# A change to a kernel

A Trainium2 kernel in raw Bass. Each change is traced through the code before it is run; then its result is given, and at the end why.

## The inputs

From the reference program:

~~~python
D_MODEL = 2048
BATCH = 1
SEQ = 256
DEPTH = 1
SB_HEADS = 8
SB_HEAD_DIM = 128
SB_WIDTH = SB_HEADS * SB_HEAD_DIM
MLA_HEADS = 8
MLA_NOPE_DIM = 128
MLA_ROPE_DIM = 64
MLA_V_DIM = 128
MLA_Q_RANK = 512
MLA_KV_RANK = 256
MLA_WIDTH = MLA_HEADS * MLA_V_DIM
MLA_QK_DIM = MLA_NOPE_DIM + MLA_ROPE_DIM
MIX_WIDTH = SB_WIDTH + MLA_WIDTH
ROPE_THETA = 10000.0
Q_BLOCK = 128
IN_PROJ_WIDTH = 3 * SB_WIDTH + MLA_Q_RANK + MLA_KV_RANK + MLA_ROPE_DIM
IN_SPLITS = [SB_WIDTH, 2 * SB_WIDTH, 3 * SB_WIDTH, 3 * SB_WIDTH + MLA_Q_RANK,
             3 * SB_WIDTH + MLA_Q_RANK + MLA_KV_RANK]
PEER_HEADS = 8
PEER_N_KEYS = 128
PEER_N_EXPERTS = PEER_N_KEYS * PEER_N_KEYS
PEER_QUERY_DIM = 256
PEER_HALF = PEER_QUERY_DIM // 2
PEER_TOPK = 16
PEER_CHUNK = 128
NORM_EPS = 1e-6
kernel_name = "hymba_sba_mla_peer_adaln_block"
_drawn_inputs = setup_inputs
def setup_inputs(seed: int = 0) -> dict:
    key = jax.random.key(seed)
    ks = jax.random.split(key, 24)
    f32 = jnp.float32
    D = D_MODEL
    def nrm(k, shape, scale):
        return jax.random.normal(k, shape, f32) * scale
    def gain(k, shape):
        return 1.0 + 0.02 * jax.random.normal(k, shape, f32)
    offset = jax.random.randint(ks[2], (BATCH, 1), 0, 1024, dtype=jnp.int32)
    positions = (offset + jnp.arange(SEQ, dtype=jnp.int32)[None, :]).astype(jnp.int32)
    return {
        "x": nrm(ks[0], (BATCH, SEQ, D), 1.0),
        "c": nrm(ks[1], (BATCH, D), 1.0),
        "positions": positions,
        "w_ada": nrm(ks[3], (DEPTH, D, 6 * D), D ** -0.5),
        "b_ada": nrm(ks[4], (DEPTH, 6 * D), 0.02),
        "norm1_g": gain(ks[5], (DEPTH, D)),
        "w_in": nrm(ks[6], (DEPTH, D, IN_PROJ_WIDTH), D ** -0.5),
        "mla_q_norm_g": gain(ks[7], (DEPTH, MLA_Q_RANK)),
        "w_uq": nrm(ks[8], (DEPTH, MLA_Q_RANK, MLA_HEADS * MLA_QK_DIM), MLA_Q_RANK ** -0.5),
        "mla_kv_norm_g": gain(ks[9], (DEPTH, MLA_KV_RANK)),
        "w_ukv": nrm(ks[10], (DEPTH, MLA_KV_RANK, MLA_HEADS * (MLA_NOPE_DIM + MLA_V_DIM)), MLA_KV_RANK ** -0.5),
        "out_norm_sba_g": gain(ks[11], (DEPTH, SB_WIDTH)),
        "out_norm_mla_g": gain(ks[12], (DEPTH, MLA_WIDTH)),
        "w_o": nrm(ks[13], (DEPTH, MIX_WIDTH, D), MIX_WIDTH ** -0.5),
        "norm2_g": gain(ks[14], (DEPTH, D)),
        "w_peer_q": nrm(ks[15], (DEPTH, D, PEER_HEADS * PEER_QUERY_DIM), D ** -0.5),
        "peer_keys1": nrm(ks[16], (DEPTH, PEER_HEADS, PEER_N_KEYS, PEER_HALF), PEER_HALF ** -0.5),
        "peer_keys2": nrm(ks[17], (DEPTH, PEER_HEADS, PEER_N_KEYS, PEER_HALF), PEER_HALF ** -0.5),
        "peer_u": nrm(ks[18], (DEPTH, PEER_N_EXPERTS, D), D ** -0.5),
        "peer_v": nrm(ks[19], (DEPTH, PEER_N_EXPERTS, D), PEER_HEADS ** -0.5),
        "final_norm_g": gain(ks[20], (D,)),
    }
def setup_inputs(seed=0):
    import zlib
    import numpy as np
    out = dict(_drawn_inputs(seed))
    spreads = {}
    factors = {'norm1_g': 3.943,
     'mla_q_norm_g': 8.0,
     'mla_kv_norm_g': 4.349,
     'out_norm_sba_g': 14.246,
     'out_norm_mla_g': 14.623,
     'norm2_g': 10.403,
     'final_norm_g': 8.47}
    for name, (base, spread) in spreads.items():
        noise = np.random.default_rng([zlib.crc32(name.encode()), seed]).standard_normal(out[name].shape)
        drawn = base * np.exp(spread * noise) if base else spread * noise
        out[name] = __import__('jax').numpy.asarray(drawn.astype(out[name].dtype))
    for name, factor in factors.items():
        out[name] = (out[name] * factor).astype(out[name].dtype)
    return out
~~~

## The kernel

This version passes the check below. Parts that the changes do not touch are left out, as marked.

~~~python
import math
from contextlib import ExitStack
import numpy as np
import concourse.bass as bass
from concourse import mybir
ALU = mybir.AluOpType
ACT = mybir.ActivationFunctionType
AX = mybir.AxisListType
F32 = mybir.dt.float32
F32R = mybir.dt.float32r
I32 = mybir.dt.int32
U32 = mybir.dt.uint32
P = 128
D = 2048
KC = D // P
T = 256
TT = T // P
H = 8
# ... lines 19 to 26 left out
QP = P // 4
KB = 1024
def build(nc, x, c, positions, w_ada, b_ada, norm1_g, w_in, mla_q_norm_g, w_uq, mla_kv_norm_g,
          w_ukv, out_norm_sba_g, out_norm_mla_g, w_o, norm2_g, w_peer_q, peer_keys1, peer_keys2,
          peer_u, peer_v, final_norm_g, out):
    ctx = ExitStack()
    nc_sem = lambda name: ctx.enter_context(nc.semaphore(name))
    BASE = 16512
    A, B, C, E = BASE, BASE + 128 * KB, BASE + 172 * KB, BASE + 196 * KB
# ... lines 36 to 43 left out
    ring = [at(f"ring{s}", A + 32 * KB * s, [P, 32 * KB // 4]) for s in range(3)]
# ... lines 45 to 83 left out
    acc4 = at("acc4", B + 40 * KB, [P, 2, 512])
# ... lines 85 to 138 left out
    filled = [nc_sem(f"bank{b}_filled") for b in range(8)]
    emptied = [nc_sem(f"bank{b}_emptied") for b in range(8)]
# ... lines 141 to 153 left out
    def full(eng, name):
        b, o = unit[name]
        eng.wait_ge(filled[b], o + 1)
# ... lines 157 to 159 left out
    def copied(eng, name):
        b, o = unit[name]
        eng.wait_ge(emptied[b], o + 1)
    class Steps:
        def __init__(self, name):
            self.sem, self.n = nc_sem(name), 0
# ... lines 166 to 169 left out
        def wait(self, eng, n=None):
            eng.wait_ge(self.sem, self.n if n is None else n)
    vec_steps, act_steps, pool_steps = Steps("vector_steps"), Steps("scalar_steps"), Steps("gpsimd_steps")
    ada_view = w_ada[0].rearrange("(kc p) n -> p kc n", p=P)
    ring_loaded = [nc_sem(f"ring{s}_loaded") for s in range(3)]
    ring_loads = [[], [], []]
    ring_read = [[], [], []]
    item = {}
    ada_summed = nc_sem("ada_summed")
    ada_columns = nc_sem("ada_columns")
    def plan_load(name, slot, read_by, pieces=1):
        item[name] = (slot, len(ring_loads[slot]))
        ring_loads[slot].append((ring_loads[slot] or [0])[-1] + pieces)
        ring_read[slot].append(read_by)
    def load(eng, name, *pieces):
        slot, n = item[name]
        if n:
            eng.wait_ge(*ring_read[slot][n - 1])
        for dst, src in pieces:
            eng.dma_start(dst, src).then_inc(ring_loaded[slot], 16)
    def loaded(eng, name):
        slot, n = item[name]
        eng.wait_ge(ring_loaded[slot], 16 * ring_loads[slot][n])
        return ring[slot]
    def unit_read(name):
        return (filled[unit[name][0]], unit[name][1] + 1)
    KH = KC // 2
    HALVED = 8
    ada_part_loaded = [nc_sem(f"ada_part{a}_loaded") for a in range(2)]
    ada_half_summed = nc_sem("ada_half_summed")
    def ada_load(eng, k):
        slot = item[f"ada{k}"][0]
        load(eng, f"ada{k}", (ring[slot][:, :].rearrange("p (kc n) -> p kc n", kc=KC),
                              ada_view[:, :, 512 * k:512 * k + 512]))
    def ada_load_parts(eng, k, first=False, parts=(0, 1)):
        for a in parts:
            if not first:
                eng.wait_ge(*((ada_half_summed, k - HALVED), (ada_summed, k))[a])
            eng.dma_start(ring[2][:, 4096 * a:4096 * a + 4096].rearrange("p (kc n) -> p kc n", kc=KH),
                          ada_view[:, KH * a:KH * a + KH, 512 * k:512 * k + 512]).then_inc(ada_part_loaded[a], 16)
    def ada_sum(k, acc=acc, chunks=range(KC)):
        dve = nc.vector
        a = acc[:, k % 2, :]
        if k < HALVED:
            w = loaded(dve, f"ada{k}")[:, :].rearrange("p (kc n) -> p kc n", kc=KC)
        else:
            w = ring[2][:, :].rearrange("p (kc n) -> p kc n", kc=KC)
        if k >= 2 and 0 in chunks:
            dve.wait_ge(ada_columns, k - 1)
        for kc in chunks:
            if k >= HALVED and kc % KH == 0:
                dve.wait_ge(ada_part_loaded[kc // KH], 16 * (k - HALVED + 1))
            if kc == 0:
                ins = nc.vector.tensor_scalar(a, w[:, 0, :], cact[:, 0:1], None, ALU.mult)
            else:
                ins = nc.vector.scalar_tensor_tensor(out=a, in0=w[:, kc, :], scalar=cact[:, kc:kc + 1],
                                                     in1=a, op0=ALU.mult, op1=ALU.add)
            if k >= HALVED and kc == KH - 1:
                ins.then_inc(ada_half_summed, 1)
                dve.wait_ge(ada_half_summed, k - HALVED + 1)
            elif kc < KC - 1:
                vec_steps.add(ins)
                vec_steps.wait(dve)
        if kc == KC - 1:
            ins.then_inc(ada_summed, 1)
    def ada_cols(k, acc=acc):
        pe = nc.tensor
        pe.wait_ge(ada_summed, k + 1)
        for b in range(4):
            ins = nc.tensor.matmul(ps[:, 7, 4 * k + b:4 * k + b + 1], acc[:, k % 2, P * b:P * b + P],
                                   ones[:, 0:1], start=True, stop=True)
        ins.then_inc(ada_columns, 1)
    ada_bias = nc_sem("ada_bias_added")
    def ada_finish(part, count):
        nc.vector.wait_ge(ada_columns, 4 * (part + count))
# ... lines 245 to 252 left out
    win_view = w_in[0].rearrange("(kc p) n -> p kc n", p=P)
    def load_group(eng, name, view, col, width, kc):
        slot = item[name][0]
        load(eng, name, (ring[slot][:, 0:kc * width].rearrange("p (kc n) -> p kc n", kc=kc),
                         view[:, :, col:col + width]))
    const_ready, vec_loaded, x_loaded, pos_loaded = map(nc_sem, ("const_ready", "vec_loaded", "x_loaded", "pos_loaded"))
    silu_exp, silu_ready, mod1_ready, row_var, row_std, row_rstd = map(
        nc_sem, ("silu_exp", "silu_ready", "mod1_ready", "row_var", "row_std", "row_rstd"))
# ... lines 261 to 280 left out
    for n in range(4):
        plan_load(f"w_o{n}", n % 2, unit_read(f"w{n}_1"))
# ... lines 283 to 288 left out
    with nc.Block() as block:
        @block.sync
        def _(sp):
# ... lines 292 to 298 left out
            load_group(sp, name, win_view, col, width, KC)
# ... lines 300 to 330 left out
        def _(pe):
# ... lines 332 to 335 left out
            for k in range(8):
                ada_cols(k)
# ... lines 338 to 354 left out
        def _(dve):
# ... lines 356 to 366 left out
            for k in range(8):
                ada_sum(k)
                if k == 2:
                    dve.wait_ge(row_var, 1)
                    nc.vector.tensor_scalar(st[:, 2:4], st[:, 0:2], 1.0 / D, EPS, ALU.mult, ALU.add).then_inc(row_var, 1)
                    dve.wait_ge(row_std, 1)
                    nc.vector.reciprocal(st[:, 2:4], st[:, 2:4]).then_inc(row_rstd, 1)
            ada_finish(0, 2)
            dve.wait_ge(ada_bias, 1)
            nc.vector.scalar_tensor_tensor(out=a1c[:, :], in0=modc[:, SC1:SC1 + KC], scalar=1.0,
                                           in1=vcA[:, 0:KC], op0=ALU.add, op1=ALU.mult).then_inc(mod1_ready, 1)
    lat_ms, lat_var, lat_std, lat_rstd, lat_normed, kpad_ready, trig_arg, trig_ready, qpe_ready = map(
        nc_sem, ("lat_ms", "lat_var", "lat_std", "lat_rstd", "lat_normed", "kpad_ready", "trig_arg", "trig_ready", "qpe_ready"))
    wuq_view = w_uq[0].rearrange("(kc p) n -> p kc n", p=P)
    wukv_view = w_ukv[0].rearrange("(kc p) n -> p kc n", p=P)
    wo_view = w_o[0].rearrange("(kc p) n -> p kc n", p=P)
    wpq_view = w_peer_q[0].rearrange("(a b i) n -> a i b n", a=4, i=QP)
    def load_wpq(eng, n):
        w = ring[item[f"w_pq{n}"][0]][:, :].rearrange("p (b n) -> p b n", b=KC)
        load(eng, f"w_pq{n}", *((w[QP * a:QP * a + QP], wpq_view[a, :, :, 512 * n:512 * n + 512]) for a in range(4)))
    def group(eng, name, width, kc):
        return loaded(eng, name)[:, 0:kc * width].rearrange("p (kc n) -> p kc n", kc=kc)
    def contract(pe, name, half, lhs, rhs, kc):
        for k in range(kc):
            ins = nc.tensor.matmul(half, lhs(k), rhs(k), start=(k == 0), stop=(k == kc - 1))
        return ins
    with nc.Block() as block:
        @block.sync
        def _(sp):
            for name, col, width in IN_ITEMS[1:]:
                load_group(sp, name, win_view, col, width, KC)
            load_group(sp, "w_uq", wuq_view, 0, H * 192, QR // P)
            load_group(sp, "w_ukv", wukv_view, 0, 2 * n_in, KVR // P)
        @block.gpsimd
        def _(pool):
            for k in range(8, 16):
                ada_load_parts(pool, k, first=(k == 8))
        @block.tensor
        def _(pe):
            for u in range(8):
                bank = take(pe, f"hT{u}")
                for k in range(2):
                    for t in range(TT):
                        ins = nc.tensor.transpose(bank[:, T * k + P * t:T * k + P * t + P],
                                                  xs[:, t, P * (2 * u + k):P * (2 * u + k) + P], ident[:, :])
                fill(ins, f"hT{u}")
            for u in range(8):
                copied(pe, f"hT{u}")
            ada_next = [8]
            for name, _, width in IN_ITEMS:
                w = group(pe, name, width, KC)
                for i in range(2):
                    bank = take(pe, f"{name}_{i}")
                    if name[0] in "cv":
                        ins = contract(pe, name, bank[:, 0:width], lambda k: hT[:, k, P * i:P * i + P],
                                       lambda k: w[:, k, :], KC)
                    else:
                        for b in range(2):
                            ins = contract(pe, name, bank[:, T * b:T * b + T],
                                           lambda k: w[:, k, P * (2 * i + b):P * (2 * i + b) + P],
                                           lambda k: hT[:, k, :], KC)
                    fill(ins, f"{name}_{i}")
                if name != "cq":
                    ada_cols(ada_next[0])
                    ada_next[0] += 1
            ada_cols(15)
# ... lines 433 to 462 left out
            wr = w.rearrange("p kc (h n) -> p kc h n", h=H)
# ... lines 464 to 476 left out
            wr = w.rearrange("p kc (h n) -> p kc h n", h=H)
# ... lines 478 to 552 left out
        def _(dve):
# ... lines 554 to 588 left out
            ada_sum(8)
            ada_sum(9)
# ... lines 591 to 610 left out
            for k in range(10, 16):
                ada_sum(k)
# ... lines 613 to 617 left out
                r1, r2 = (rt[:, k, :].rearrange("p (h n) -> p h n", h=H) for k in range(2))
                v.add(nc.vector.tensor_tensor(r1, bank[:, :, 0:HALF], cs, ALU.mult))
                step(nc.vector.tensor_tensor(r2, bank[:, :, HALF:ROPE], sn, ALU.mult))
                step(nc.vector.tensor_tensor(q[:, :, 0:HALF], r1, r2, ALU.subtract))
                v.add(nc.vector.tensor_tensor(r1, bank[:, :, HALF:ROPE], cs, ALU.mult))
                ins = nc.vector.tensor_tensor(r2, bank[:, :, 0:HALF], sn, ALU.mult)
                empty(ins, f"qpe{t}")
                copied(dve, f"qpe{t}")
                nc.vector.tensor_tensor(q[:, :, HALF:ROPE], r1, r2, ALU.add).then_inc(qpe_ready, 1)
                dve.wait_ge(qpe_ready, t + 1)
            ada_finish(2, 2)
    JOBS = 2 * H
    neg_abs, log_term, decay_ready, log_weight, weight_exp, weights_ready = map(
        nc_sem, ("neg_abs", "log_term", "decay_ready", "log_weight", "weight_exp", "weights_ready"))
    row_max, row_exp, probs_ready, squares_ready, squares_summed, x2_loaded = map(
        nc_sem, ("row_max", "row_exp", "probs_ready", "squares_ready", "squares_summed", "x2_loaded"))
    SCALED, DECAY, WEIGHT = 0, 1, 2
    PROB, PROBT = 0, 1
    def diagonals(ap):
        return ap.rearrange("p (b n) -> p b n", n=P)[:, 0:3:2, :]
    def steps(k, *stages):
        return [(s, k - lag) for lag, s in stages if 0 <= k - lag < JOBS]
    with nc.Block() as block:
        @block.sync
        def _(sp):
            for n in range(2):
                load_group(sp, f"w_o{n}", wo_view, 512 * n, 512, KC)
            full(sp, "z14")
# ... lines 646 to 652 stand in the diff
                h, bank = j // 2, take(pe, f"z{j}")
                if j % 2 == 0:
                    nc.tensor.matmul(bank[:, 0:T], sbk[:, h, 0:P], sbq[:, h, :], start=True, stop=True)
                    ins = nc.tensor.matmul(bank[:, T:T + P], sbk[:, h, P:T], sbq[:, h, P:T], start=True, stop=True)
                else:
                    for i in range(TT):
                        o = bank[:, P * i:P * i + P * (i + 1)]
                        nc.tensor.matmul(o, qnT[:, h, P * i:P * i + P], knT[:, h, 0:P * (i + 1)], start=True, stop=False)
                        ins = nc.tensor.matmul(o, qpeT[:, h // 2, P * i:P * i + P], kpeT[:, h % 2, 0:P * (i + 1)],
                                               start=False, stop=True)
                fill(ins, f"z{j}")
            def middle(j):
                k, bank = (j // 2) % 2, take(pe, f"r{j}")
                if j % 2 == 0:
                    pe.wait_ge(decay_ready, j // 2 + 1)
                    d = za[k][:, DECAY, :]
                    nc.tensor.matmul(bank[:, 0:T], tri[:, :], d[:, 0:T], start=True, stop=False)
                    nc.tensor.matmul(bank[:, P:T], ones[:, :], d[:, T:T + P], start=False, stop=True)
                    ins = nc.tensor.matmul(bank[:, T:T + P], tri[:, :], d[:, T:T + P], start=True, stop=True)
                else:
                    pe.wait_ge(probs_ready, j // 2 + 1)
                    for b in range(3):
                        ins = nc.tensor.transpose(bank[:, P * b:P * b + P], ma[k][:, PROB, P * b:P * b + P], ident[:, :])
                fill(ins, f"r{j}")
            def values(j):
                h, k = j // 2, (j // 2) % 2
                if j % 2 == 0:
                    pe.wait_ge(weights_ready, h + 1)
                    w, val = za[k][:, WEIGHT, :], sbv
                else:
                    copied(pe, f"r{j}")
                    w, val = ma[k][:, PROBT, :], vm
                bank = take(pe, f"o{j}")
                nc.tensor.matmul(bank[:, 0:T], val[:, 0, P * h:P * h + P], w[:, 0:T], start=True, stop=False)
                fill(nc.tensor.matmul(bank[:, P:T], val[:, 1, P * h:P * h + P], w[:, T:T + P], start=False, stop=True),
                     f"o{j}")
            def squares(j):
                pe.wait_ge(squares_ready, j + 1)
                nc.tensor.matmul(ps[:, 6 - j % 2, 0:T], ones[:, :], sq[:, j % 2, :], start=(j < 2),
                                 stop=(j >= JOBS - 2)).then_inc(squares_summed, 1)
            for b in (5, 6):
                pe.wait_ge(emptied[b], used[b])
# ... lines 695 to 700 stand in the diff
                if j % 2 == 0:
                    b = full(act, f"z{j}")
                    empty(nc.scalar.activation(za[(j // 2) % 2][:, SCALED, :], b[:, 0:384], ACT.Copy, scale=SB_SCALE), f"z{j}")
            def first(j):
                h, k = j // 2, (j // 2) % 2
                if j % 2 == 0:
                    w = za[k][:, WEIGHT, :]
                    act.wait_ge(neg_abs, h + 1)
                    act_steps.add(nc.scalar.activation(w, w, ACT.Exp))
                    act_steps.wait(act)
                    nc.scalar.activation(w, w, ACT.Ln, bias=1.0).then_inc(log_term, 1)
                else:
                    act.wait_ge(row_max, h + 1)
                    for i in range(TT):
                        s = ma[k][:, PROB, P * i:P * i + P * (i + 1)]
                        ins = nc.scalar.activation(s, s, ACT.Exp, bias=mxd[:, k, 2 + i:3 + i], scale=MLA_SCALE,
                                                   accum_out=mxd[:, k, 4 + i:5 + i])
                    ins.then_inc(row_exp, 1)
            def second(j):
                h, k = j // 2, (j // 2) % 2
                if j % 2 == 0:
                    w = za[k][:, WEIGHT, :]
                    act.wait_ge(log_weight, h + 1)
                    nc.scalar.activation(w, w, ACT.Exp).then_inc(weight_exp, 1)
                else:
                    b = full(act, f"r{j}")
                    empty(nc.scalar.copy(ma[k][:, PROBT, :], b[:, 0:384]), f"r{j}")
# ... lines 728 to 736 left out
            for k in range(JOBS + 5):
# ... lines 738 to 740 left out
        def _(dve):
# ... lines 742 to 769 left out
                    dve.wait_ge(log_term, h + 1)
                    step(nc.vector.scalar_tensor_tensor(out=d, in0=za[k][:, SCALED, :], scalar=0.0,
                                                        in1=za[k][:, WEIGHT, :], op0=ALU.max, op1=ALU.add))
                    nc.vector.tensor_tensor(diagonals(d), diagonals(d), mask_sb[:, :].unsqueeze(1).broadcast_to([P, 2, P]),
                                            ALU.mult).then_inc(decay_ready, 1)
            def second(j):
                h, k = j // 2, (j // 2) % 2
                if j % 2 == 0:
                    w = za[k][:, WEIGHT, :]
                    b = full(dve, f"r{j}")
                    empty(nc.vector.scalar_tensor_tensor(out=w, in0=b[:, 0:384], scalar=-1.0, in1=za[k][:, SCALED, :],
                                                         op0=ALU.mult, op1=ALU.add), f"r{j}")
                    copied(dve, f"r{j}")
                    nc.vector.tensor_scalar(w, w, 0.0, None, ALU.min).then_inc(log_weight, 1)
                else:
                    dve.wait_ge(row_exp, h + 1)
                    step(nc.vector.reciprocal(mxd[:, k, 6:8], mxd[:, k, 4:6]))
                    for i in range(TT):
                        s = ma[k][:, PROB, P * i:P * i + P * (i + 1)]
                        ins = nc.vector.tensor_scalar(s, s, mxd[:, k, 6 + i:7 + i], None, ALU.mult)
                    ins.then_inc(probs_ready, 1)
            def masked(j):
                h, k = j // 2, (j // 2) % 2
                if j % 2 == 0:
                    w = za[k][:, WEIGHT, :]
                    dve.wait_ge(weight_exp, h + 1)
                    nc.vector.tensor_tensor(diagonals(w), diagonals(w), mask_sb[:, :].unsqueeze(1).broadcast_to([P, 2, P]),
                                            ALU.mult).then_inc(weights_ready, 1)
# ... lines 798 to 803 stand in the diff
        nc_sem, ("mix_high", "mix_low", "weights_high", "weights_low_by_vector", "weights_low_by_gpsimd", "weights_high_read"))
    x2_stored, h2_high, a2_ready, sh2_ready, keys_loaded = map(
# ... lines 806 to 811 stand in the diff
            self.slot = item[name][0]
            self.high = high[self.c % len(high)]
            self.depth = len(high)
# ... lines 815 to 821 stand in the diff
            nc.scalar.copy(self.high[:, :], self.whole).then_inc(made, 1)
        def low_count(self, by_vec, by_pool):
            return (by_vec, self.c // 4 + 1) if self.k % 4 == 0 else (by_pool, 3 * (self.c // 4) + self.k % 4)
        def make_low(self, eng, ops, high_made, done):
            eng.wait_ge(high_made, self.c + 1)
            ops.tensor_tensor(self.low, self.whole, self.high[:, :].bitcast(F32), ALU.subtract).then_inc(done, 1)
    def quartered(rows, t):
        return rows[:, t, :].rearrange("p (b a i) -> p a b i", a=4, i=QP)
    def in_quarters(rows, t):
        return rows[:, t, :].rearrange("p (a b i) -> p a b i", a=4, i=QP)
    def h2_evict(eng, u):
        bank = full(eng, f"h2T{u}")
        for k in range(2):
            ch = 2 * u + k
            if eng is nc.scalar:
                ins = nc.scalar.activation(h2T[:, ch, :], bank[:, T * k:T * k + T], ACT.Identity,
                                           bias=sh2q[:, ch:ch + 1], scale=a2q[:, ch:ch + 1])
            else:
                ins = nc.vector.tensor_scalar(h2T[:, ch, :], bank[:, T * k:T * k + T], a2q[:, ch:ch + 1],
                                              sh2q[:, ch:ch + 1], ALU.mult, ALU.add)
        empty(ins, f"h2T{u}")
# ... lines 843 to 852 stand in the diff
        @block.gpsimd
        def _(pool):
            for a in range(4):
                for r in range(4):
                    ins = nc.gpsimd.tensor_copy(quarter(sh2q, a, r), modc[QP * r:QP * r + QP, SH2 + 4 * a:SH2 + 4 * a + 4])
            ins.then_inc(sh2_ready, 1)
            pool.wait_ge(sh2_ready, 1)
            for n in range(4):
# ... lines 861 to 870 stand in the diff
                bank = take(pe, f"gb{g}")
                for q in range(4):
                    col = modc[:, G1 + 4 * g + q:G1 + 4 * g + q + 1]
                    ins = nc.tensor.matmul(bank[:, P * q:P * q + P], col.broadcast_to([P, P]), ident[:, :], start=True, stop=True)
                fill(ins, f"gb{g}")
            for n in range(4):
                banks = [take(pe, f"w{n}_{t}") for t in range(TT)]
                for k in range(KC):
                    w = Chunk(f"w_o{n}", n, k, wo_high)
                    if n == 0:
                        pe.wait_ge(mix_low, k + 1)
                    pe.wait_ge(*w.low_count(w_low_vec, w_low_pool))
                    for t in range(TT):
                        tokens = slice(P * t, P * t + P)
                        nc.tensor.matmul(banks[t], mix_high_part[:, k, tokens], w.high[:, :], start=(k == 0), stop=False)
                        ins = nc.tensor.matmul(banks[t], mix_low_part[:, k, tokens], w.high[:, :], start=False, stop=False)
                    ins.then_inc(w_high_read, 1)
                    for t in range(TT):
# ... lines 889 to 897 stand in the diff
                bank = take(pe, f"h2T{u}")
                for k in range(2):
                    for t in range(TT):
                        ins = nc.tensor.transpose(bank[:, T * k + P * t:T * k + P * t + P],
                                                  xs2[:, t, P * (2 * u + k):P * (2 * u + k) + P], ident[:, :])
                fill(ins, f"h2T{u}")
        @block.scalar
        def _(act):
            for g in range(4):
                b = full(act, f"gb{g}")
                empty(nc.scalar.copy(g1b[:, 512 * g:512 * g + 512], b), f"gb{g}")
            act.wait_ge(grp_var, 2)
            nc.scalar.activation(rs_g[:, :, :], rs_g[:, :, :], ACT.Sqrt).then_inc(grp_std, 1)
            def square(m):
                n, t = m // 2, m % 2
                act.wait_ge(x2_part, m + 1)
                if m:
                    act.wait_ge(x2_squared, m)
                nc.scalar.activation(junk2[:, :], x2[:, t, 512 * n:512 * n + 512], ACT.Square,
                                     accum_out=st[:, 8 + 4 * t + n:9 + 4 * t + n]).then_inc(x2_squared, 1)
            for n in range(4):
                for k in range(KC):
                    if n == 0:
                        act.wait_ge(mix_ready, k + 1)
                        nc.scalar.copy(mix_high_part[:, k, :], mix[:, k, :]).then_inc(mix_high, 1)
                    Chunk(f"w_o{n}", n, k, wo_high).make_high(act, w_high, w_high_read)
                    if n and k == 8:
                        square(2 * n - 2)
# ... lines 926 to 937 left out
        def _(dve):
# ... lines 939 to 946 left out
            def weights_low(n, k):
                Chunk(f"w_o{n}", n, k, wo_high).make_low(dve, nc.vector, w_high, w_low_vec)
            def mixed_low(h):
                dve.wait_ge(mix_high, h + 1)
                nc.vector.tensor_tensor(mix_low_part[:, h, :], mix[:, h, :], mix_high_part[:, h, :].bitcast(F32),
                                        ALU.subtract).then_inc(mix_low, 1)
            for h in range(2 * H):
                nc.vector.scalar_tensor_tensor(out=mix[:, h, :], in0=mix[:, h, :], scalar=vcB[:, 22 + h:23 + h],
                                               in1=rs_g[:, h // H, :], op0=ALU.mult, op1=ALU.mult).then_inc(mix_ready, 1)
                if h >= 2:
                    mixed_low(h - 2)
                    if h % 4 == 2:
                        weights_low(0, h - 2)
            mixed_low(2 * H - 2)
            mixed_low(2 * H - 1)
            dve.wait_ge(x2_loaded, 16)
            copied(dve, "gb3")
            def residual(m):
                n, t = m // 2, m % 2
                cols = slice(512 * n, 512 * n + 512)
                b = full(dve, f"w{n}_{t}")
                if m >= 2:
                    dve.wait_ge(x2_part, m - 1)
                empty(nc.vector.tensor_tensor(tmpo[:, m % 2, :], b, g1b[:, cols], ALU.mult), f"w{n}_{t}")
                copied(dve, f"w{n}_{t}")
                nc.vector.tensor_tensor(x2[:, t, cols], x2[:, t, cols], tmpo[:, m % 2, :], ALU.add).then_inc(x2_part, 1)
            for n in range(4):
                if n:
                    weights_low(n, 0)
# ... lines 976 to 985 stand in the diff
            step(nc.vector.reduce_sum(st[:, 0:2], st[:, 8:16].rearrange("p (t n) -> p t n", n=4), AX.X))
            nc.vector.tensor_scalar(st[:, 2:4], st[:, 0:2], 1.0 / D, EPS, ALU.mult, ALU.add).then_inc(x2_var, 1)
            dve.wait_ge(x2_std, 1)
            nc.vector.reciprocal(st[:, 2:4], st[:, 2:4]).then_inc(x2_rstd, 1)
            ada_finish(4, 1)
            dve.wait_ge(ada_bias, 3)
            for a in range(4):
                for r in range(4):
                    o, i, cols = quarter(a2q, a, r), slice(QP * r, QP * r + QP), slice(4 * a, 4 * a + 4)
                    ins = nc.vector.scalar_tensor_tensor(out=o, in0=modc[i, SC2:SC2 + KC][:, cols], scalar=1.0,
                                                         in1=vcA[i, KC:2 * KC][:, cols], op0=ALU.add, op1=ALU.mult)
            ins.then_inc(a2_ready, 1)
            dve.wait_ge(x2_rstd, 1)
            nc.vector.tensor_scalar(quartered(xs2, 1), in_quarters(x2, 1), st[:, 3:4], None, ALU.mult).then_inc(xs2_vec, 1)
            dve.wait_ge(a2_ready, 1)
            dve.wait_ge(sh2_ready, 1)
            for u in range(0, 8, 2):
                h2_evict(nc.vector, u + 1)
    g2_stored = nc_sem("g2_stored")
    u_loaded = [nc_sem(f"u{s}_loaded") for s in range(3)]
    v_loaded = [nc_sem(f"v{s}_loaded") for s in range(3)]
    u_view = peer_u[0].rearrange("(s q j) (a c) -> j a q s c", j=NTILES, q=QP, a=4)
    UP = 64
    def load_u_tile(eng, slot, tile):
        for a in range(4):
            eng.dma_start(ubuf[slot][QP * a:QP * a + QP, :].rearrange("q (s c) -> q s c", s=4), tile(a)).then_inc(u_loaded[slot], 16)
    v_view = peer_v[0].rearrange("(p j) d -> j p d", j=NTILES)
    with nc.Block() as block:
        @block.sync
        def _(sp):
            for n in range(1, 4):
                load_wpq(sp, n)
            load_u_tile(sp, 0, lambda a: u_view[0, a])
            load_u_tile(sp, 1, lambda a: u_view[1, a])
            sp.wait_ge(ada_columns, 24)
            load_u_tile(sp, 2, lambda a: u_view[2, a])
            copied(sp, "g2r")
            sp.dma_start(g2_dram.rearrange("o (r q) -> (o r) q", q=P), g2row[:, :]).then_inc(g2_stored, 16)
# ... lines 1024 to 1030 stand in the diff
            pe.wait_ge(keys_loaded, 32)
            for u in range(4):
                bank = take(pe, f"kT{u}")
                for q in range(4):
                    ins = nc.tensor.transpose(bank[:, P * q:P * q + P], knat[:, u // 2, 4 * (u % 2) + q, :], ident[:, :])
                fill(ins, f"kT{u}")
            def query(u):
                w = group(pe, f"w_pq{u // 2}", 512, KC)
                bank = take(pe, f"p{u}")
                for s in range(2):
                    b = 2 * (u % 2) + s
                    ins = contract(pe, "", bank[:, T * s:T * s + T], lambda k: w[:, k, P * b:P * b + P],
                                   lambda k: h2T[:, k, :], KC)
                fill(ins, f"p{u}")
            def score(u):
                copied(pe, f"p{u}")
                bank = take(pe, f"sc{u}")
                for s in range(2):
                    for t in range(TT):
                        ins = nc.tensor.matmul(bank[:, P * (2 * s + t):P * (2 * s + t) + P], pq[:, u % 2, s, P * t:P * t + P],
                                               kT[:, H * s + u, :], start=True, stop=True)
                fill(ins, f"sc{u}")
            query(0)
            for u in range(4):
                copied(pe, f"kT{u}")
            for u in range(H):
# ... lines 1057 to 1063 stand in the diff
        @block.scalar
        def _(act):
            for u in range(4):
                b = full(act, f"kT{u}")
                empty(nc.scalar.copy(kT[:, 4 * u:4 * u + 4, :].rearrange("p h n -> p (h n)"), b), f"kT{u}")
            def query(u):
                b = full(act, f"p{u}")
                if u >= 2:
                    full(act, f"sc{u - 2}")
                empty(nc.scalar.copy(pq[:, u % 2, :, :].rearrange("p s t -> p (s t)"), b), f"p{u}")
            query(0)
            for u in range(8):
                nc.scalar.copy(h2s[:, 2 * u:2 * u + 2, 0, :], h2T[:, 2 * u:2 * u + 2, :]).then_inc(h2_high, 1)
            act.wait_ge(x2_stored, 16)
            for u in range(H):
                if u + 1 < H:
                    query(u + 1)
                b = full(act, f"sc{u}")
                empty(nc.scalar.copy(s_all[:, :, 2 * u:2 * u + 2, :], b.rearrange("p (s t n) -> p t s n", s=2, t=TT)), f"sc{u}")
# ... lines 1083 to 1089 stand in the diff
                    vec_steps.add(nc.vector.tensor_tensor(h2s[:, c, 1, :], h2T[:, c, :], h2s[:, c, 0, :].bitcast(F32), ALU.subtract))
            ada_finish(5, 1)
            b = full(dve, "g2r")
            empty(nc.vector.tensor_copy(g2row[:, :], b[0:KC, 0:P]), "g2r")
    transposed, high_ready, multiplied, hid_ready = map(nc_sem, ("u_transposed", "u_high_ready", "u_multiplied", "hid_ready"))
    vec_low_ready, pool_low_ready = nc_sem("u_low_ready_by_vector"), nc_sem("u_low_ready_by_gpsimd")
    best_shifted, best_exp, gate_ready = map(nc_sem, ("best_shifted", "best_exp", "gate_ready"))
    FIRST, TURN, TOPK_TURNS, LAST = 2, 3, 2 * TT * H, 3
    TURNS = (NTILES - FIRST - LAST) // TURN
    assert FIRST + TURN * TURNS + LAST == NTILES
    POOL_LOW = (0, 1, 3)
    VEC_LOW = tuple(g for g in range(4) if g not in POOL_LOW)
    class Tile:
        def __init__(self, base, turn=0):
            self.base, self.turn = base, turn
            self.n = base + TURN * turn
            self.slot = base % 3
        def group(self, g):
            return 4 * self.n + g
        def early(self, n):
            return isinstance(self.n, int) and self.n < n
        def low_ready(self, g):
            sem, mine = (pool_low_ready, POOL_LOW) if g in POOL_LOW else (vec_low_ready, VEC_LOW)
            return sem, len(mine) * self.n + mine.index(g) + 1
    def low(eng, tile, g):
        eng.wait_ge(high_ready, tile.group(g) + 1)
        (nc.gpsimd if g in POOL_LOW else nc.vector).tensor_tensor(
            ulo[g][:, :], uT[g][:, :], uhi[g][:, :].bitcast(F32), ALU.subtract).then_inc(tile.low_ready(g)[0], 1)
    with nc.Block() as block:
# ... lines 1119 to 1197 left out
        def _(dve):
# ... lines 1199 to 1211 left out
            def top16(part, side, src, again):
# ... lines 1213 to 1215 left out
                elif part == 1:
                    nc.vector.max_index(first[1], first[0], src)
                    nc.vector.match_replace(again, first[0], src, -3e38)
                elif part == 2:
# ... lines 1220 to 1254 left out
            def topk(part, i):
                if part == 0:
                    topk_load(i)
                elif part < 9:
                    side = (part - 1) // 4
                    top16((part - 1) % 4, side, wk[:, 0, side, :], wk[:, 1, side, :])
                elif part == 9:
                    topk_candidates()
                elif part < 14:
                    top16(part - 10, 2, cand[:, 0, :], cand[:, 1, :])
                elif part == 15:
                    topk_places(i)
                elif part == 17:
                    topk_match()
                elif part == 19:
                    topk_pick()
                elif part == 21:
                    topk_select(i)
            def body(tile, turn=None, part=0, last=False):
                for g in range(4):
# ... lines 1275 to 1278 left out
                    elif not last:
# ... lines 1280 to 1302 left out
    slots_turned, slots_ready, columns_negated, distance_ready, slot_copied, slot_seen = map(
        nc_sem, ("slots_turned", "slots_ready", "columns_negated", "distance_ready", "slot_copied", "slot_seen"))
    rows_ready, columns_ready, fourth_ready, gates_made, gated = map(
        nc_sem, ("rows_ready", "columns_ready", "fourth_ready", "gates_made", "gated"))
# ... lines 1307 to 1394 left out
    v_high, v_low, h_high, h_low, down = map(nc_sem, ("v_high", "v_low", "hid_high", "hid_low", "down"))
    x2_back, g2_back, fg_loaded, y_scaled, y_added, y_squared, y_var, y_std, y_rstd, y_done, out_stored = map(
        nc_sem, ("x2_back", "g2_back", "fg_loaded", "y_scaled", "y_added", "y_squared", "y_var", "y_std", "y_rstd", "y_done", "out_stored"))
# ... lines 1398 to 1404 left out
    def down_tiles(eng, body):
        for j in range(VFIRST):
            body(Down(j))
        with eng.Fori(0, (NTILES - VFIRST) // VTURN) as i:
            for k in range(VTURN):
                body(Down(VFIRST + k, i))
    with nc.Block() as block:
# ... lines 1412 to 1467 left out
        def _(dve):
# ... lines 1469 to 1484 left out
            for t in range(TT):
                for c in range(4):
                    cols = slice(512 * c, 512 * c + 512)
                    nc.vector.tensor_tensor(yo[:, t, cols], ps[:, 4 * t + c, :], g2b[:, cols], ALU.mult).then_inc(y_scaled, 1)
                    dve.wait_ge(y_scaled, 4 * t + c + 1)
                    nc.vector.tensor_tensor(yo[:, t, cols], yo[:, t, cols], x2r[:, t, cols], ALU.add).then_inc(y_added, 1)
# ... lines 1491 to 1499 left out
_INS = ["x", "c", "positions", "w_ada", "b_ada", "norm1_g", "w_in", "mla_q_norm_g", "w_uq", "mla_kv_norm_g", "w_ukv",
        "out_norm_sba_g", "out_norm_mla_g", "w_o", "norm2_g", "w_peer_q", "peer_keys1", "peer_keys2", "peer_u",
# ... lines 1502 to 1515 left out
~~~

## The check

Each version is built for the chip and then run in the instruction-level simulator with its race detector on. The run must end, and the outputs must be finite and agree with the reference within bounds. A version can fail by a data race, a semaphore race, a deadlock, NaN or inf, wrong values, a read of memory that it has not written, or a refusal by the build. The simulator fills memory that was never written with NaN and refuses most reads of bytes that still belong to an earlier tile.

## Change 1, to the kernel above

~~~diff
--- before.py
+++ after.py
@@ -646,7 +646,8 @@
             sp.dma_start(x2[:, :, :], x_view).then_inc(x2_loaded, 16)
         @block.gpsimd
         def _(pool):
-            ada_load_parts(pool, 16)
+            for k in range(16, 19):
+                ada_load_parts(pool, k)
         @block.tensor
         def _(pe):
             def scores(j):
@@ -695,6 +696,8 @@
             for k in range(JOBS + 5):
                 for stage, j in steps(k, (0, scores), (2, middle), (4, values), (5, squares)):
                     stage(j)
+                if k in (10, 18):
+                    ada_cols(16 + k // 18)
         @block.scalar
         def _(act):
             def scaled(j):
@@ -798,6 +801,8 @@
             for k in range(JOBS + 5):
                 for stage, j in steps(k, (1, decay), (2, second), (3, masked), (0, begin)):
                     stage(j)
+                if k < JOBS:
+                    ada_sum(16 + k // 8, chunks=range(2 * (k % 8), 2 * (k % 8) + 2))
     grp_var, grp_std, mix_ready, x2_part, x2_squared, x2_var, x2_std, x2_rstd, xs2_act, xs2_vec = map(
         nc_sem, ("grp_var", "grp_std", "mix_ready", "x2_part", "x2_squared", "x2_var", "x2_std", "x2_rstd", "xs2_act", "xs2_vec"))
     mix_high, mix_low, w_high, w_low_vec, w_low_pool, w_high_read = map(
@@ -806,6 +811,14 @@
         nc_sem, ("x2_stored", "h2_high", "a2_ready", "sh2_ready", "keys_loaded"))
     def quarter(t, a, r):
         return t[QP * a:QP * a + QP, :].rearrange("p (q r) -> p r q", r=4)[:, r, :]
+    wo_half_loaded = nc_sem("wo_first_half_loaded")
+    def load_halves(eng, n):
+        name = f"w_o{n}"
+        w = ring[item[name][0]][:, :].rearrange("p (kc n) -> p kc n", kc=KC)
+        cols = slice(512 * n, 512 * n + 512)
+        eng.wait_ge(w_high_read, KC * (n - 2) + KH + 1)
+        eng.dma_start(w[:, 0:KH, :], wo_view[:, 0:KH, cols]).then_inc(wo_half_loaded, 16)
+        load(eng, name, (w[:, KH:KC, :], wo_view[:, KH:KC, cols]))
     class Chunk:
         def __init__(self, name, n, k, high):
             self.c, self.name, self.k = KC * n + k, name, k
@@ -815,7 +828,9 @@
             self.whole = ring[self.slot][:, 512 * k:512 * k + 512]
             self.low = ring_low[self.slot][:, 512 * k:512 * k + 512]
         def make_high(self, act, made, read):
-            if self.k == 0:
+            if self.c >= 2 * KC and self.k == 0:
+                act.wait_ge(wo_half_loaded, 16 * (self.c // KC - 1))
+            elif self.k == (KH if self.c >= 2 * KC else 0):
                 loaded(act, self.name)
             if self.c >= self.depth:
                 act.wait_ge(read, self.c - self.depth + 1)
@@ -843,10 +858,10 @@
     with nc.Block() as block:
         @block.sync
         def _(sp):
-            load_group(sp, "w_o2", wo_view, 512 * 2, 512, KC)
+            load_halves(sp, 2)
             for s, k in enumerate((peer_keys1, peer_keys2)):
                 sp.dma_start(knat[:, s, :, :], k[0].rearrange("h n q -> n h q")).then_inc(keys_loaded, 16)
-            load_group(sp, "w_o3", wo_view, 512 * 3, 512, KC)
+            load_halves(sp, 3)
             load_wpq(sp, 0)
             sp.wait_ge(x2_part, 8)
             sp.dma_start(x2_dram, x2[:, :, :].rearrange("p t d -> p (t d)")).then_inc(x2_stored, 16)
@@ -861,10 +876,10 @@
                 for k in range(KC):
                     if k % 4:
                         Chunk(f"w_o{n}", n, k, wo_high).make_low(pool, nc.gpsimd, w_high, w_low_pool)
-                    if k == 11 and n < 3:
-                        ada_load_parts(pool, 17 + n, parts=(0,))
-                    if k == 2 and n > 0:
-                        ada_load_parts(pool, 16 + n, parts=(1,))
+                    if k == 11 and n in (1, 2):
+                        ada_load_parts(pool, 18 + n, parts=(0,))
+                    if k == 2 and n > 1:
+                        ada_load_parts(pool, 17 + n, parts=(1,))
         @block.tensor
         def _(pe):
             for g in range(4):
@@ -889,9 +904,9 @@
                         ins = nc.tensor.matmul(banks[t], mix_high_part[:, k, P * t:P * t + P], w.low, start=False, stop=(k == KC - 1))
                         if k == KC - 1:
                             fill(ins, f"w{n}_{t}")
-                    if k == 5 and n > 0:
-                        ada_cols(15 + n, acc4)
-            ada_cols(19, acc4)
+                    if k == 5 and n > 1:
+                        ada_cols(16 + n, acc4)
+            ada_cols(20, acc4)
             pe.wait_ge(xs2_act, 1)
             pe.wait_ge(xs2_vec, 1)
             for u in range(8):
@@ -976,10 +991,10 @@
                     weights_low(n, 4)
                     residual(2 * n - 2)
                     residual(2 * n - 1)
-                for q in range(4):
-                    ada_sum(16 + n, acc4, range(4 * q, 4 * q + 4))
-                    if n and q < 2:
-                        weights_low(n, 8 + 4 * q)
+                    for q in range(4):
+                        ada_sum(17 + n, acc4, range(4 * q, 4 * q + 4))
+                        if q < 2:
+                            weights_low(n, 8 + 4 * q)
             residual(6)
             residual(7)
             dve.wait_ge(x2_squared, 8)
@@ -1024,7 +1039,7 @@
             sp.wait_ge(x2_stored, 16)
         @block.gpsimd
         def _(pool):
-            for k in range(20, 24):
+            for k in range(21, 24):
                 ada_load_parts(pool, k)
         @block.tensor
         def _(pe):
@@ -1057,7 +1072,7 @@
                 if u + 1 < H:
                     query(u + 1)
                 score(u)
-                if u % 2:
+                if u % 2 and u > 1:
                     ada_cols(20 + u // 2)
             pe.wait_ge(ada_bias, 4)
             fill(nc.tensor.transpose(take(pe, "g2r")[0:KC, 0:P], modc[:, G2:G2 + KC], ident[:, :]), "g2r")
@@ -1083,7 +1098,8 @@
         @block.vector
         def _(dve):
             for k in range(20, 24):
-                ada_sum(k)
+                if k > 20:
+                    ada_sum(k)
                 for u in range(2 * (k - 20), 2 * (k - 20) + 2):
                     dve.wait_ge(h2_high, u + 1)
                     c = slice(2 * u, 2 * u + 2)
~~~

### Trace

1. The diff, hunk by hunk.
   - Attention gpsimd: `ada_load_parts` for 16, 17, 18 (ring[2], `ada_part_loaded`).
   - Attention tensor: `ada_cols(16)` at k=10 and `ada_cols(17)` at k=18 (PSUM bank 7, default `acc`).
   - Attention vector: `ada_sum(16)` and `ada_sum(17)`, two chunks per trip.
   - New semaphore `wo_half_loaded`, and `load_halves` for w_o2 and w_o3.
   - `make_high` waits on the two halves separately.
   - w_o gpsimd: loads parts of 19 and 20.
   - w_o tensor: `ada_cols` 18, 19, 20 with `acc4`.
   - w_o vector: `ada_sum` 18, 19, 20 for n=1..3.
   - Peer block: loads, sums and columns for 21 to 23 only.

2. Attention loads. For k=16 the waits are `ada_half_summed` >= 8 and `ada_summed` >= 16, both left by block 2. For k=17 they are 9 and 17, and for k=18 they are 10 and 18. Vector trips 0..7 sum item 16 (chunks 0-1 up to 14-15), and trips 8..15 sum item 17. Part 0 of 17 is issued after chunk 7 of 16, and part 1 after chunk 15. Each load follows the consumption of its half, so each `ada_part_loaded[a]` has one DMA in flight. Closed.

3. Attention columns. `ada_sum(16)` waits `ada_columns` >= 15 and `ada_sum(17)` waits 16; block 2 ended at 16. PE at k=10 waits `ada_summed` >= 17, reached at vector trip 7. At k=18 it waits 18, reached at trip 15. The vector's steps up to those trips need no PE work later than those points in the printed pipeline. No cycle appears. The `acc` address and the bank table are left out, so an overlay of `acc` or another user of bank 7 cannot be settled.

4. w_o ada items. Part 0 of 19 is issued at n=1, k=11, with `ada_half_summed` >= 11, which comes from `ada_sum(18)` at q=1 of n=1, before `weights_low(1, 12)`. Part 1 of 19 is at n=2, k=2 and waits `ada_summed` >= 19. Item 20 is the same one trip later: 12 and 20. `ada_sum(20)` reuses `acc4[:, 0]` and waits `ada_columns` >= 19, so `ada_cols(18)` has read it. These close.

5. Peer block. Item 21 waits `ada_half_summed` >= 13 and `ada_summed` >= 21, both met after 20. `ada_cols` runs at u=3, 5, 7 for 21, 22, 23, ending at 24, as `sp.wait_ge(ada_columns, 24)` needs. `ada_sum(21)` waits 20. Counts agree.

6. Overwriting half of a slot early. `load_halves(2)` waits `w_high_read` >= 16*0+8+1 = 9. Is the low part of chunk 7 still being read? Increment 9 is attached to chunk 8's high matmul, issued after chunk 7's `w.low` matmuls. The Trainium skill, on TensorE, says matmuls start and complete in program order, so chunks 0..7 are finished. For n=3 the count is 16+9 = 25, chunk 24 overall, the same argument on slot 1. The second half still goes through `load`, with its `unit_read` wait. The overwrite is safe.

7. Counts of the half loads. ACT at c=32 waits `wo_half_loaded` >= 16*(2-1) = 16, and at c=48 it waits 32. At k=8 it calls `loaded`, and each w_o item contributes one increment of 16, matching `pieces=1`. Values match, but can the wait for 16 be met by the wrong DMA?

8. SP order is: wait 9, half DMA of w_o2 (+16); wait for w0_1, second DMA of w_o2; two key DMAs; wait `w_high_read` >= 25, half DMA of w_o3 (+16 on the same semaphore). What makes the first half DMA complete before the second is issued? The only waits on `wo_half_loaded` are ACT's, and the first is at c=32. `w_high_read` = 25 needs ACT to have made only chunks 0..24, all from w_o0 and w_o1. SP waits on nothing that the first half DMA produces. So both DMAs may be in flight, both adding to one semaphore, while ACT waits for 16.

9. Does sharing the SP queue order them? The Trainium skill's "DMA: Bandwidth & Descriptors" says completion is not FIFO per issuing engine. It also says two DMAs in flight on one semaphore can let the first's wait pass early. ACT could therefore read chunk 32 while part of the first half has not landed. The second DMA is not ordered after ACT's wait for 16 either, since c=32 is beyond chunk 24. In contrast, `ring_loaded` is per slot and each reload waits for the slot's previous reader, and the two DMAs on `keys_loaded` are waited for with their total of 32. Nothing closes this suspicion; it is a wait that different increments can meet.

10. Bank 7 at the end of the w_o block. PE now issues `ada_cols(20, acc4)`, writing columns 80..83 of bank 7. `ada_finish(4, 1)` waits only `ada_columns` >= 20, which `ada_cols(19)` at n=3, k=5 already supplies. Formerly 20 included the last column group of that block. The vector's other waits before it are `full` of w3_1, filled before `ada_cols(20)` is issued, and ACT's `x2_squared` and `x2_std`. None covers `ada_cols(20)`. The body of `ada_finish` is left out, but it waits for the columns, whose only home is bank 7. Under the Trainium skill's PSUM page, a TensorE write and a VectorE read of one bank and quadrant collide even at different columns. In ordinary timing PE is likely finished long before, yet the semaphores do not order the two.

11. Weighing. No deadlock or wrong count shows. The riskiest access met first is ACT's wait for 16 on `wo_half_loaded`, with two unordered SP DMAs incrementing it; this holds on every schedule as a missing order. The bank 7 overlap comes later in the block and is a second candidate, as a data race. The forecast is a semaphore race on the half-load semaphore, with a data race as the lesser alternative.

Verdict before the run: it fails with a semaphore race (chance of passing: 9 in 100).

### Result

The version failed with a semaphore race.

~~~text
SemaphoreRace: SP (I-2522) increments semaphore 180:wo_first_half_loaded from 16 to 32 and is not ordered after Activation (I-3314)'s wait for it >= 16, which can be met by SP (I-2516) (incremented it to 16) and also by this update: on hardware the wait may pass after either.
~~~

## Trying a fix

Steps 8 and 9 found it: SP's I-2516 and I-2522 are the halves of w_o2 and w_o3, and Activation's I-3314 waits for 16. SP must see 16 before issuing the second; this needs no new semaphore. Step 10's bank 7 overlap needs the vector engine to wait for 21.

~~~diff
--- before.py
+++ after.py
@@ -862,4 +862,5 @@
             for s, k in enumerate((peer_keys1, peer_keys2)):
                 sp.dma_start(knat[:, s, :, :], k[0].rearrange("h n q -> n h q")).then_inc(keys_loaded, 16)
+            sp.wait_ge(wo_half_loaded, 16)
             load_halves(sp, 3)
             load_wpq(sp, 0)
@@ -1003,4 +1004,5 @@
             dve.wait_ge(x2_std, 1)
             nc.vector.reciprocal(st[:, 2:4], st[:, 2:4]).then_inc(x2_rstd, 1)
+            dve.wait_ge(ada_columns, 21)
             ada_finish(4, 1)
             dve.wait_ge(ada_bias, 3)
~~~

The increment to 32 is now ordered after the one to 16 that Activation's wait counts, so only the first half can meet that wait. SP waits for its own earlier DMA, and `ada_cols(20, acc4)` needs only `ada_sum(20)`, already issued by the vector engine, so neither wait closes a cycle. Counts stay as they were. The remaining risk is a later fault that the first report hid, perhaps in left-out lines or over `acc`. Chance of passing: 85 in 100.

The patched version passed the check.

The run confirms that the shared semaphore is safe once SP waits for 16; the patched version was not run on a chip. The patch cures the fault. It gives up the overlap of the two first-half loads; a semaphore for each would keep it. The forecast says that `ada_cols(20, acc4)` "needs only `ada_sum(20)`": it also follows the w_o3 matmuls in the tensor queue, but `residual(7)` has waited for those. No run tested the wait for 21 alone.

## Why change 1 failed

The deciding rule is that an increment which a wait did not count is safe when it is ordered after the wait, or after the increments that the wait counted. Before the change each w_o load was one DMA on its slot's `ring_loaded`, and each reload waited for the slot's previous reader.

By the Trainium skill's "DMA: Bandwidth & Descriptors" a chip could be harmed: increments from both loads could fill the count while some of w_o2's first half is stale, giving wrong weights. The waits in between make it unlikely.

The trace in hindsight. The trace's forecast was right, and steps 8 and 9 decided it. The first result did not settle step 10, the bank 7 doubt, since that run stopped first; the doubt rests on the left-out body of `ada_finish`. The patched version adds `dve.wait_ge(ada_columns, 21)` before `ada_finish(4, 1)`, so it does not have that missing order, but its pass does not show that the check would have refused the version without this wait. Step 3 left the placement of `acc` and the bank table open. The message does not speak to them; the patched version passed with both as they were.

To carry over. When several DMAs add to one semaphore and a wait counts only the earlier ones, as with the pieces of split loads here, check for each later DMA on it that its issue is ordered after the wait for the earlier count, or after the increments which that wait counts; a wait on the consumers of an older buffer does not give that order unless those consumers are themselves ordered after that wait or those increments.
